# A change to a kernel

A Trainium2 kernel in raw Bass. Each change is traced through the code before it is run; then its result is given, and at the end why.

## The inputs

From the reference program:

~~~python
D_MODEL = 1024
BATCH = 1
SEQ = 256
DEPTH = 2
POOL_GROUPS = 4
POOL_GROUP_DIM = 64
POOL_WINDOWS = (2, 4, 8, 16)
POOL_DIM = POOL_GROUPS * POOL_GROUP_DIM
ATT_HEADS = 8
HEAD_DIM = 64
ATT_DIM = ATT_HEADS * HEAD_DIM
MOBA_BLOCK = 256
MOBA_TOPK = 3
MOBA_Q_CHUNK = 64
ROPE_THETA = 10000.0
SGU_GROUPS = 4
SGU_GROUP_DIM = 64
SGU_DIM = SGU_GROUPS * SGU_GROUP_DIM
SGU_CHUNK = 128
CONV_DIM = 256
CONV_WIDTH = 31
N_BRANCH = 4
FF_DIM = -(-8 * D_MODEL // (3 * 256)) * 256
IN_DIM = POOL_DIM + 3 * ATT_DIM + 2 * SGU_DIM + 2 * CONV_DIM
EPS = 1e-6
NEG = -1e30
kernel_name = 'hybrid_pool_moba_sgu_conv_gated_block'
_drawn_inputs = setup_inputs
def setup_inputs(seed: int = 0) -> dict:
    key = jax.random.key(seed)
    ks = jax.random.split(key, 32)
    L, D = DEPTH, D_MODEL
    def nrm(k, shape, scale):
        return jax.random.normal(k, shape, jnp.float32) * scale
    x = nrm(ks[0], (BATCH, SEQ, D), 1.0)
    positions = (jax.random.randint(ks[1], (BATCH, 1), 0, 1024) + jnp.arange(SEQ)[None, :]).astype(jnp.int32)
    return {
        'x': x,
        'positions': positions,
        'norm_mix_g': 1.0 + nrm(ks[2], (L, D), 0.05),
        'w_in': nrm(ks[3], (L, D, IN_DIM), D ** -0.5),
        'w_gate': nrm(ks[4], (L, D, N_BRANCH * D), D ** -0.5),
        'b_gate': nrm(ks[5], (L, N_BRANCH * D), 0.1),
        'pool_w': nrm(ks[6], (L, POOL_GROUPS, POOL_GROUP_DIM, POOL_GROUP_DIM), POOL_GROUP_DIM ** -0.5),
        'pool_scale': 1.0 + nrm(ks[7], (L, POOL_DIM), 0.1),
        'sgu_norm_g': 1.0 + nrm(ks[8], (L, SGU_DIM), 0.05),
        'sgu_norm_b': nrm(ks[9], (L, SGU_DIM), 0.02),
        'sgu_w': nrm(ks[10], (L, SGU_GROUPS, SGU_CHUNK, SGU_CHUNK), SGU_CHUNK ** -0.5),
        'sgu_b': 1.0 + nrm(ks[11], (L, SGU_GROUPS, SGU_CHUNK), 0.1),
        'conv_w': nrm(ks[12], (L, CONV_WIDTH, CONV_DIM), CONV_WIDTH ** -0.5),
        'conv_b': nrm(ks[13], (L, CONV_DIM), 0.02),
        'conv_norm_g': 1.0 + nrm(ks[14], (L, CONV_DIM), 0.05),
        'conv_norm_b': nrm(ks[15], (L, CONV_DIM), 0.02),
        'w_proj_a': nrm(ks[16], (L, POOL_DIM, D), POOL_DIM ** -0.5),
        'w_proj_b': nrm(ks[17], (L, ATT_DIM, D), ATT_DIM ** -0.5),
        'w_proj_c': nrm(ks[18], (L, SGU_DIM, D), SGU_DIM ** -0.5),
        'w_proj_d': nrm(ks[19], (L, CONV_DIM, D), CONV_DIM ** -0.5),
        'w_o': nrm(ks[20], (L, D, D), D ** -0.5),
        'norm_ffn_g': 1.0 + nrm(ks[21], (L, D), 0.05),
        'w_ffn_in': nrm(ks[22], (L, D, 2 * FF_DIM), D ** -0.5),
        'w_ffn_out': nrm(ks[23], (L, FF_DIM, D), FF_DIM ** -0.5),
        'final_norm_g': 1.0 + nrm(ks[24], (D,), 0.05),
    }
def setup_inputs(seed=0):
    import zlib
    import numpy as np
    out = dict(_drawn_inputs(seed))
    spreads = {}
    factors = {'sgu_norm_g': 3.877,
     'sgu_norm_b': 8.0,
     'conv_b': 3.351,
     'conv_norm_b': 6.914,
     'conv_norm_g': 3.013}
    for name, (base, spread) in spreads.items():
        noise = np.random.default_rng([zlib.crc32(name.encode()), seed]).standard_normal(out[name].shape)
        drawn = base * np.exp(spread * noise) if base else spread * noise
        out[name] = __import__('jax').numpy.asarray(drawn.astype(out[name].dtype))
    for name, factor in factors.items():
        out[name] = (out[name] * factor).astype(out[name].dtype)
    return out
~~~

## The kernel

This version passes the check below. Parts that the changes do not touch are left out, as marked.

~~~python
from contextlib import ExitStack
import numpy as np
import concourse.bass as bass
from concourse import mybir
ALU = mybir.AluOpType
ACT = mybir.ActivationFunctionType
AX = mybir.AxisListType
F32 = mybir.dt.float32
F32R = mybir.dt.float32r
BF16 = mybir.dt.bfloat16
I32 = mybir.dt.int32
P = 128
# ... lines 13 to 15 left out
HEAD_DIM = 64
ROPE_THETA = 10000.0
PAD = 16
RING = 3
UC = 256
W_IN_UNITS = (("q", 256), ("q", 512), ("k", 768), ("k", 1024), ("sgu_v", 2048), ("glu_gate", 2560),
# ... lines 22 to 74 left out
def build(nc, T, out, inv_freq, inv_count):
    L, D, IN_DIM = T["w_in"].shape
    S = T["x"].shape[1]
    FF = T["w_ffn_out"].shape[1]
    KT = D // P
    TT = S // P
# ... lines 81 to 84 left out
    with ExitStack() as ctx:
        def sb(name, shape, dt=F32):
            return ctx.enter_context(nc.sbuf_tensor(name, shape, dt))
        def sem(name):
            return ctx.enter_context(nc.semaphore(name))
        raw = [sb(f"raw{s}", [P, 8 * UC]) for s in range(RING)]
        w_hi = [sb(f"w_hi{s}", [P, 8 * UC], F32R) for s in range(RING)]
        w_lo = [sb(f"w_lo{s}", [P, 8 * UC], F32R) for s in range(RING)]
# ... lines 93 to 95 left out
        act_hi, act_lo = act2[:, :, 0, :], act2[:, :, 1, :]
# ... lines 97 to 131 left out
        gains = sb("gains", [P, 2 * L * KT])
# ... lines 133 to 142 left out
        ident = sb("ident", [P, P])
# ... lines 144 to 149 left out
        ifreq = sb("ifreq", [P, 1])
# ... lines 151 to 161 left out
        banks = ctx.enter_context(nc.psum_tensor("bank", [P, 8, 512], F32))
        bank = [banks[:, b, :] for b in range(8)]
        raw_full = [sem(f"raw_full{s}") for s in range(RING)]
        raw_claimed = sem("raw_claimed")
        swap_claimed = sem("swap_claimed")
        hi_ready = [sem(f"hi_ready{s}") for s in range(RING)]
        lo_ready = [sem(f"lo_ready{s}") for s in range(RING)]
        w_used = [sem(f"w_used{s}") for s in range(RING)]
# ... lines 170 to 195 left out
        act_hi_ready = sem("act_hi_ready")
        act_lo_ready = sem("act_lo_ready")
# ... lines 198 to 224 left out
        madd_done = sem("madd_done")
        ffhi_ready = sem("ffhi_ready")
        fflo_ready = sem("fflo_ready")
        mats_seen = sem("mats_seen")
        rows_in = [sem(f"rows_in{l}") for l in range(L)]
        mats_in = [sem(f"mats_in{l}") for l in range(L)]
        params_free = sem("params_free")
# ... lines 232 to 240 stand in the diff
        icnt_in = sem("icnt_in")
        gfin_in = sem("gfin_in")
        g_ready = sem("g_ready")
        pre_const = sem("pre_const")
        tail_chain = sem("tail_chain")
        ssq_ready = sem("ssq_ready")
        base_ready = sem("base_ready")
# ... lines 248 to 253 left out
        def free_at(l, b, what, after=False):
# ... lines 255 to 257 left out
        def kview(t):
            return t[:, :].rearrange("p (k n) -> p k n", n=UC)
        def wide(t):
            return t[:, :].rearrange("p (k n) -> p k n", n=D)
        def low(b):
            return bank[b][:, :].rearrange("p (f s) -> p f s", f=2)
        def conv_m(w):
            return (conv_p if w % 4 < 2 else conv_n)[:, w % 2, :]
        def across(t):
            return t[:, :].rearrange("p (k n) -> p k n", n=512)
        def quarter_of(owner, dp):
            return owner[:, dp % 2, 512 * (dp // 2):512 * (dp // 2) + 512]
        def gate_bias(branch, h):
# ... lines 271 to 276 stand in the diff
            return banks[:, b:b + 2, S:2 * S]
        x_nat = gates[:, 0:8, :].rearrange("p k s -> p (k s)").rearrange("p (t d) -> p t d", t=TT)
        g_fin = gates[:, 8:12, :].rearrange("p k s -> p (k s)")
        o_nat = gates[:, 16:24, :].rearrange("p k s -> p (k s)").rearrange("p (t d) -> p t d", t=TT)
        pos_i = gates[:, 8, :].bitcast(I32)
        posf, ang, turns = (gates[:, a:b, :] for a, b in ((9, 10), (10, 11), (11, 13)))
        junk = gates[:, 24:32, :].rearrange("p k s -> p (k s)").rearrange("p (h n) -> p h n", h=4)
        def load_x(queue, i):
            cs = slice(i * 2 * P, (i + 1) * 2 * P)
            queue.dma_start(x_nat[:, :, cs], T["x"][0].rearrange("(t p) d -> p t d", p=P)[:, :, cs])\
                .then_inc(x_in[i], 16)
        def load_quarter(queue, u, i):
            c0, ks = W_IN_UNITS[u][1], slice(2 * i, 2 * i + 2)
            queue.dma_start(kview(raw[u])[:, ks, :],
                            T["w_in"][0].rearrange("(k p) n -> p k n", p=P)[:, ks, c0:c0 + UC])\
                .then_inc(quarter_in[u][i] if i < 3 else raw_full[u], 16)
        def load_rows(queue, l):
            for name, (r0, k) in ROWS.items():
                src = T[name][l]
# ... lines 296 to 300 left out
        def load_mats(queue, l):
            queue.dma_start(ws_nat[:, :, :], T["sgu_w"][l].rearrange("g t s -> t g s")).then_inc(mats_in[l], 16)
            queue.dma_start(ln_g[:, :], T["sgu_norm_g"][l].partition_broadcast(P)).then_inc(mats_in[l], 16)
            queue.dma_start(ln_b[:, :], T["sgu_norm_b"][l].partition_broadcast(P)).then_inc(mats_in[l], 16)
            for g in range(4):
                half = slice(64 * (g % 2), 64 * (g % 2) + 64)
                queue.dma_start(sgu_bias[half, g // 2, :], T["sgu_b"][l, g].partition_broadcast(64))\
                    .then_inc(mats_in[l], 16)
                queue.dma_start(pool_w[half, g // 2, half], T["pool_w"][l, g]).then_inc(mats_in[l], 16)
# ... lines 310 to 314 left out
        def _(sp):
            def load(l, slot, use, src, n=UC):
                sp.wait_ge(lo_ready[slot], l * USES + use + 1)
                sp.sem_inc(raw_claimed, 1)
                sp.dma_start(raw[slot][:, :].rearrange("p (k n) -> p k n", n=n), src)\
                    .then_inc(raw_full[slot], 16)
            def swap(l, i):
                sp.wait_ge(bank_free[i], free_at(l, i, f"unit{i}", True))
                sp.sem_inc(swap_claimed, 1)
                src = qk[:, 2 * i:2 * i + 2, :]
                for half in range(2):
                    for head in range(2):
                        a, b = 64 * head + 32 * half, 64 * head + 32 * (1 - half)
                        sp.dma_start(swapped[a:a + 32, 2 * i:2 * i + 2, :], src[b:b + 32, :, :])\
                            .then_inc(swap_in[i], 16)
            def cols(w, l, c0):
                return w[l].rearrange("(k p) n -> p k n", p=P)[:, :, c0:c0 + UC]
            def part_k(w, l, kh, c0):
                return w[l].rearrange("(h k p) n -> h p k n", p=P, h=2)[kh, :, :, c0:c0 + 512]
            def load_bias(l, branch, h):
                if branch == 3:
                    buf, n = 2, 2 * 512
                    sp.wait_ge(s_done, (l + 1) * 2 * HP)
                else:
                    buf, n = h, 512
                    nth = GATE_BRANCH.index(branch)
                    if nth:
                        for u in (U_GATE + 4 * (nth - 1) + 2 * h, U_GATE + 4 * (nth - 1) + 2 * h + 1):
                            sp.wait_ge(bank_free[u % 4], free_at(l, u % 4, f"unit{u}", True))
                    elif h == 0:
                        sp.wait_ge(bank_free[2], free_at(l, 2, "unit6", True))
                    else:
                        sp.wait_ge(wst_done, l + 1)
                c0 = branch * D + 512 * h
                sp.dma_start(bias_bufs[buf][:, 0:n], T["b_gate"][l][c0:c0 + n].partition_broadcast(P))\
                    .then_inc(bias_in[buf], 16)
            def down(l, r0):
                return T["w_ffn_out"][l].rearrange("(j k p) n -> j p k n", p=P, k=2)[r0]
            def ffn_load(l, kind, j, slot, use):
                if kind == "G":
                    load(l, slot, use, T["w_ffn_in"][l].rearrange("(k p) (h j n) -> h j p k n", p=P, h=2, n=UC)[0, j])
                elif kind == "U":
                    load(l, slot, use, T["w_ffn_in"][l].rearrange("(k p) (h j n) -> h j p k n", p=P, h=2, n=UC)[1, j])
                else:
# ... lines 359 to 375 stand in the diff
                    if u in BIAS_LOADS:
                        load_bias(l, *BIAS_LOADS[u])
                    if u < U_GATE and W_IN_UNITS[u][0] in ("v0", "v1"):
                        load(l, slot, use, part_k(T["w_in"], l, u - 7, 1280), n=512)
                    elif u < U_GATE:
                        load(l, slot, use, cols(T["w_in"], l, W_IN_UNITS[u][1]))
                    elif gate_of(u):
                        branch, j = gate_of(u)
                        load(l, slot, use, part_k(T["w_gate"], l, j % 2, branch * D + j // 2 * 512), n=512)
                    elif u in (U_PROJ_A, U_PROJ_C, U_PROJ_D):
                        w = T["w_proj_" + {U_PROJ_A: "a", U_PROJ_C: "c", U_PROJ_D: "d"}[u]]
                        load(l, slot, use, w[l].rearrange("(k p) n -> p k n", p=P), n=D)
                    elif u < U_WO:
                        load(l, slot, use, T["w_proj_b"][l].rearrange("(j k p) n -> j p k n", p=P, k=2)[u - U_PROJ_B],
                             n=D)
                    else:
                        kh, c = divmod(u - U_WO, 2)
                        load(l, slot, use, part_k(T["w_o"], l, kh, c * 512), n=512)
                ffn_load(l, "G", 0, U_FFN % RING, U_FFN // RING)
                ffn_load(l, "U", 0, (U_FFN + 1) % RING, (U_FFN + 1) // RING)
                with sp.Fori(0, FF_ITERS) as it:
# ... lines 397 to 404 left out
            sp.wait_ge(x_ready, x_at(L, 0, -1))
            sp.dma_start(g_fin, T["final_norm_g"].partition_broadcast(P)).then_inc(gfin_in, 16)
            sp.wait_ge(out_act, 1)
            store(sp, 0)
            for t in range(TT):
                sp.wait_ge(out_dve, t + 1)
                store(sp, 2 + t)
            sp.wait_ge(out_done, 16 * 2 * TT)
        @block.gpsimd
        def _(pool):
            nc.gpsimd.memset(zeros[:, :], 0.0).then_inc(pre_const, 1)
            nc.gpsimd.memset(ident[:, :], 0.0).then_inc(pre_const, 1)
            pool.wait_ge(pre_const, 2)
            nc.gpsimd.affine_select(out=ident[:, :], in_=ident[:, :], compare_op=ALU.not_equal, fill=1.0,
                                    base=0, pattern=[[-1, P]], channel_multiplier=1).then_inc(pre_const, 1)
            nc.gpsimd.memset(ones[:, :], 1.0).then_inc(pre_const, 1)
            nc.gpsimd.memset(causal[:, :], 0.0)
            nc.gpsimd.memset(conv_h[:, :, :], 0.0)
            nc.gpsimd.memset(pool_w[:, :, :], 0.0)
            nc.gpsimd.memset(xa[:, :, 0:PAD], 0.0).then_inc(pre_const, 1)
            pool.wait_ge(pre_const, 5)
            nc.gpsimd.tensor_copy(ident16[:, :], ident[:, :])
            nc.gpsimd.affine_select(out=causal[:, :], in_=causal[:, :], compare_op=ALU.is_ge, fill=NEG,
# ... lines 428 to 434 stand in the diff
            n = [0]
            def link(l, ins):
                n[0] += 1
                ins.then_inc(pool_chain, 1)
                pool.wait_ge(pool_chain, n[0])
            def conv_taps2(l, w0, w1):
                for w in range(w0, w1):
                    pool.wait_ge(conv_mul, l * CW + w + 1)
                    tmp = conv_m(w)
                    if w == 0:
                        cb = ROWS["conv_b"][0] + 1
                        ins = nc.gpsimd.tensor_tensor(conv_a[:, 1, :], tmp, par[:, cb:cb + 1].to_broadcast([P, S]),
                                                      ALU.add)
                    else:
                        pool.wait_ge(conv_tap2, l * CW + w)
                        ins = nc.gpsimd.tensor_tensor(conv_a[:, 1, :], conv_a[:, 1, :], tmp, ALU.add)
                    ins.then_inc(conv_tap2, 1)
            for l in range(L):
# ... lines 453 to 463 left out
                link(l, nc.gpsimd.tensor_tensor(s2[:, :, 1:E], xa[:, :, 1:E], xa[:, :, 0:E - 1], ALU.add))
                link(l, nc.gpsimd.tensor_tensor(s4[:, :, 4:E], s2[:, :, 4:E], s2[:, :, 2:E - 2], ALU.add))
                link(l, nc.gpsimd.tensor_tensor(s8[:, 8:E], s4[:, 1, 8:E], s4[:, 1, 4:E - 4], ALU.add))
                link(l, nc.gpsimd.tensor_tensor(s16[:, 16:E], s8[:, 16:E], s8[:, 8:E - 8], ALU.add))
                for g, total in enumerate((s2[:, 0], s4[:, 0], s8, s16)):
                    half = slice(64 * (g % 2), 64 * (g % 2) + 64)
                    link(l, nc.gpsimd.tensor_tensor(pooled[half, g // 2, :], total[half, PAD:E],
                                                    icnt[half, g // 2, :], ALU.mult))
                nc.gpsimd.tensor_tensor(pooled[:, :, :], pooled[:, :, :], xa[:, :, PAD:E], ALU.subtract)\
                    .then_inc(pooled_ready, 1)
                conv_taps2(l, POOL_TAPS_FIRST, CW)
                for i in range(8):
                    dp = i % 4
                    b, which = (4 + dp, "C") if i < 4 else (dp, "B")
                    pool.wait_ge(bank_free[b], free_at(l, b, which, True))
                    m = gates[:, 2 * dp:2 * dp + 2, :].rearrange("p f s -> p (f s)")
                    nc.gpsimd.tensor_tensor(m, m, mtmp[:, i % 2, :], ALU.add).then_inc(madd_done, 1)
# ... lines 481 to 491 stand in the diff
                act.sem_inc(w_used[s], 1)
            for b in range(4):
                act.sem_inc(bank_free[b], 1)
            def copy(o, i):
                return nc.scalar.activation(o, i, ACT.Copy)
            def split(l, slot, use):
                act.wait_ge(raw_full[slot], (l * USES + use + 1) * 16)
                act.wait_ge(w_used[slot], l * USES + use + 1)
                copy(w_hi[slot][:, :], raw[slot][:, :]).then_inc(hi_ready[slot], 1)
            def xg_hi(l, n, i):
                act.wait_ge(x_ready, x_at(l, n, i))
                for f in range(2):
                    k = 2 * i + f
                    last = nc.scalar.activation(act_hi[:, k, :], x_res[:, k, :], ACT.Copy,
                                                scale=gains[:, l * KT + n * L * KT + k:l * KT + n * L * KT + k + 1])
                last.then_inc(act_hi_ready, 1)
# ... lines 508 to 511 left out
            def rms_copy(l, n):
                b, what = (6, "R1") if n == 0 else (7, "R2")
                act.wait_ge(rms_done, l * 2 + (n + 1))
                copy(rms_b[:, 0, :], bank[b][:, 0:S]).then_inc(bank_free[b], 1)
            def unit_done(l, u):
                act.wait_ge(w_used[u % RING], l * USES + (u // RING + 2))
            def evac(l, u):
                b = u % 4
                if u < 4:
                    unit_done(l, u)
                    copy(qk[:, 2 * u:2 * u + 2, :], low(b)).then_inc(bank_free[b], 1)
                elif u == 4:
                    unit_done(l, u)
                    act.wait_ge(diag_ready, l * 2 + 1)
                    for t in range(TT):
                        last = nc.scalar.activation(zv[:, t, :], low(b)[:, t, :], ACT.Gelu_apprx_tanh,
                                                    scale=rms_t[:, t:t + 1])
# ... lines 529 to 534 left out
                elif u == 5:
                    act.wait_ge(bank_free[b], free_at(l, b, "unit5", True))
                    nc.scalar.activation(glu_t[:, :, :], glu_t[:, :, :], ACT.Tanh, scale=0.5).then_inc(glu_ready, 1)
# ... lines 538 to 547 left out
                elif u in (U_GATE_D + 2, U_WO):
                    for i in (0, 1) if u < U_WO else (2, 3):
                        act.wait_ge(mt_done, l * 4 + i + 1)
                        copy(y_hi[:, 2 * i:2 * i + 2, :], low(4 + i)).then_inc(act_hi_ready, 1)
# ... lines 552 to 566 left out
            def misc(l, u):
# ... lines 568 to 584 left out
                if u == 7:
                    act.wait_ge(wst_done, l + 1)
                    copy(wsT[:, :, :], bank[6][:, :].rearrange("p (g s) -> p g s", g=4)).then_inc(bank_free[6], 1)
# ... lines 588 to 596 left out
                if u - 1 in ATT:
                    hp = ATT.index(u - 1)
                    act.wait_ge(rden_ready, l * HP + hp + 1)
                    for i in range(2):
                        for q, (a, b) in enumerate(((0, P), (P, 3 * P))):
                            c = 2 * q + i
                            last = nc.scalar.activation(probs[:, i, a:b], probs[:, i, a:b], ACT.Copy,
                                                        scale=rden[:, c:c + 1])
                    last.then_inc(probs_ready, 1)
                if u - 2 in ATT:
                    hp = ATT.index(u - 2)
                    for i in range(2):
                        act.wait_ge(pt_done, l * 2 * HP + 2 * hp + i + 1)
                        copy(probsT[:, i, :], bank[6 + i][:, 0:3 * P]).then_inc(bank_free[6 + i], 1)
                if u - 3 in ATT:
                    hp = ATT.index(u - 3)
                    act.wait_ge(pv_done, l * HP + hp + 1)
                    copy(y_hi[:, 2 + hp, :], bank[6][:, 0:S]).then_inc(yhi_ready, 1)
                if u == 14:
                    act.wait_ge(yc_ready, l + 1)
                    copy(y_hi[:, 6:8, :], yc_f).then_inc(yhi_ready, 1)
                if u == 16:
                    act.wait_ge(pool_done, l + 1)
                    for f in range(2):
                        c = ROWS["pool_scale"][0] + f
                        last = nc.scalar.activation(ya_f[:, f, :], bank[7][:, f * S:(f + 1) * S], ACT.Copy,
                                                    scale=par[:, c:c + 1])
                    last.then_inc(bank_free[7], 1)
                    act.wait_ge(bank_free[7], free_at(l, 7, "pool", True))
                    copy(y_hi[:, 0:2, :], ya_f).then_inc(yhi_ready, 1)
                if u == 22:
                    act.wait_ge(ct2_done, l + 1)
                    for f in range(2):
                        last = nc.scalar.activation(yd_f[:, f, :], bank[5][:, f * S:(f + 1) * S], ACT.Identity,
                                                    scale=half_cn[:, f:f + 1], bias=half_cn[:, 2 + f:3 + f])
# ... lines 632 to 634 left out
                if u == 24:
                    act.wait_ge(yd_ready, l + 1)
                    copy(y_hi[:, 8:10, :], yd_f[:, :, :]).then_inc(yhi_ready, 1)
                if u in ACT_TAPS:
                    w0 = sum(ACT_TAPS[v] for v in ACT_TAPS if v < u)
                    for w in range(w0, w0 + ACT_TAPS[u]):
# ... lines 641 to 646 left out
                        nc.scalar.activation(conv_m(w), src, ACT.Copy, scale=par[:, c:c + 1])\
                            .then_inc(conv_mul, 1)
            def ffn_corr(l, slot, use, j, up, first=False):
# ... lines 650 to 653 left out
                copy(o[:, 0, :], c[:, 0, :])
                act.wait_ge(w_used[slot], l * USES + (use + 2))
                copy(o[:, 1, :], c[:, 1, :]).then_inc(corr_copied, 1)
# ... lines 657 to 659 left out
            def ffn_hi(l, even, j):
                act.wait_ge(ffa_ready, l * FF_STEPS + (j + 1))
                copy(ff_hi[:, 0 if even else 1, :, :], ff_a).then_inc(ffhi_ready, 1)
            def quarter(u, i):
                act.wait_ge(quarter_in[u][i] if i < 3 else raw_full[u], 16)
                act.wait_ge(w_used[u], 1)
                copy(kview(w_hi[u])[:, 2 * i:2 * i + 2, :], kview(raw[u])[:, 2 * i:2 * i + 2, :])\
                    .then_inc(quarter_hi[u] if i < 3 else hi_ready[u], 1)
            def first_x(i):
# ... lines 669 to 676 stand in the diff
            act.wait_ge(gains_ready, 1)
            first_x(0)
            first_x(1)
            quarter(0, 1)
            for i in (2, 3):
                quarter(0, i)
# ... lines 683 to 689 stand in the diff
                for i in range(4):
                    act.wait_ge(act_lo_ready, i + 1)
                    nc.scalar.activation(sq[:, 2 * i:2 * i + 2, :], low(4 + i), ACT.Square).then_inc(sq_done, 1)
                keep_x(3)
            first_norm()
            for l in range(L):
                if l > 0:
                    split(l, 0, 0)
# ... lines 698 to 700 left out
                    split(l, 1, 0)
# ... lines 702 to 705 left out
                    split(l, 2, 0)
                for u in range(U_FFN):
# ... lines 708 to 710 left out
                    if not urgent:
                        split(l, (u + 3) % RING, (u + 3) // RING)
                    evac(l, u)
                    misc(l, u)
                    if urgent:
                        split(l, (u + 3) % RING, (u + 3) // RING)
                ffn_corr(l, U_FFN % RING, U_FFN // RING, 0, False, True)
                split(l, (U_FFN + 3) % RING, (U_FFN + 3) // RING)
# ... lines 719 to 738 left out
            def last_square(n):
# ... lines 740 to 742 left out
                else:
                    act.wait_ge(w_used[(UNITS - 1) % RING], L * USES + 1)
                nc.scalar.activation(junk[:, dp, :], bank[4 + dp][:, :], ACT.Square, accum_out=ssq[:, dp:dp + 1])\
                    .then_inc(ssq_ready, 1)
            def root(t):
                act.wait_ge(ssq_ready, 2 * t + 2)
                act.wait_ge(base_ready, t + 1)
                nc.scalar.activation(st[:, 4 + t:5 + t], ssq[:, 2 + t:3 + t], ACT.Sqrt, scale=1.0 / D,
                                     bias=st[:, t:t + 1]).then_inc(root_ready, 1)
            def scaled_half(t):
# ... lines 753 to 755 left out
                nc.scalar.activation(o, o, ACT.Copy, scale=st[:, 2 + t:3 + t]).then_inc(out_act, 1)
# ... lines 757 to 767 left out
        def _(pe):
# ... lines 769 to 772 left out
            def weights(l, slot, use):
                pe.wait_ge(lo_ready[slot], l * USES + use + 2)
            def bank_wait(l, b, what):
                pe.wait_ge(bank_free[b], free_at(l, b, what))
            def unit(l, slot, b, a_hi=act_hi, a_lo=act_lo):
                hi, lo = kview(w_hi[slot]), kview(w_lo[slot])
                for f in range(2):
                    fs = slice(f * P, f * P + P)
                    for k in range(KT):
# ... lines 782 to 799 stand in the diff
                for t in range(TT):
                    ts = slice(t * P, t * P + P)
                    for k in range(KT):
                        o = low(b)[:, t, :]
                        nc.tensor.matmul(o, act_hi[:, k, ts], hi[:, k, :], start=(k == 0), stop=False)
                        nc.tensor.matmul(o, act_hi[:, k, ts], lo[:, k, :], start=False, stop=False)
                        last = nc.tensor.matmul(o, act_lo[:, k, ts], hi[:, k, :], start=False, stop=(k == KT - 1))
                last.then_inc(w_used[slot], 1)
            def unit_tokens(slot, half, out_banks, tile=None):
                hi, lo = across(w_hi[slot]), across(w_lo[slot])
                for t in range(TT):
                    ts, o = slice(t * P, t * P + P), bank[out_banks[t]][:, :]
                    for k in range(4):
                        kk = 4 * half + k
                        nc.tensor.matmul(o, act_hi[:, kk, ts], hi[:, k, :], start=(kk == 0), stop=False)
                        nc.tensor.matmul(o, act_hi[:, kk, ts], lo[:, k, :], start=False, stop=False)
                        last = nc.tensor.matmul(o, act_lo[:, kk, ts], hi[:, k, :], start=False, stop=(kk == KT - 1))
                    if tile is not None and half == 1 and t == 0:
                        last.then_inc(tile, 1)
                last.then_inc(w_used[slot], 1)
            def unit_wo(slot, kh, c):
                hi, lo = across(w_hi[slot]), across(w_lo[slot])
                for f in range(4):
                    fs = slice(f * P, f * P + P)
                    for k in range(4):
                        kk = 4 * kh + k
                        last = mm3(low(2 * c + f // 2)[:, f % 2, :], hi[:, k, fs], lo[:, k, fs], y_hi[:, kk, :],
# ... lines 827 to 829 left out
                last.then_inc(w_used[slot], 1)
            def proj_rows(slot, b0, in_hi, in_lo, first, last_k, done=None, order=range(4), free=None):
                hi, lo = wide(w_hi[slot]), wide(w_lo[slot])
# ... lines 833 to 845 left out
                last.then_inc(w_used[slot], 1)
            def merged_turn(l, h):
                pe.wait_ge(merged_ready, l * 4 + 2 * h + 2)
                for j in range(2):
                    b = 4 + 2 * h + j
                    bank_wait(l, b, "T")
# ... lines 852 to 857 left out
            def ffn_half(slot, b, f, ks):
                hi, lo, fs = kview(w_hi[slot]), kview(w_lo[slot]), slice(f * P, f * P + P)
# ... lines 860 to 865 left out
            def unit_rows(slot, e, last_k, done=None):
                hi, lo = wide(w_hi[slot]), wide(w_lo[slot])
# ... lines 868 to 875 left out
                last.then_inc(w_used[slot], 1)
# ... lines 877 to 891 left out
            def misc(l, u):
# ... lines 893 to 938 left out
                if u == 13:
# ... lines 940 to 942 left out
                    for g in range(4):
                        for t in range(TT):
                            c0 = (g // 2) * S + t * P
# ... lines 946 to 948 left out
                if u - 3 in ATT:
                    hp = ATT.index(u - 3)
                    for i in range(2):
                        pe.wait_ge(bank_free[6 + i], free_at(l, 6 + i, f"PT{hp}", True))
                        o = bank[6][64 * i:64 * i + 64, :]
                        c0 = (2 * hp + i) * HEAD_DIM
# ... lines 955 to 966 left out
                if u == 21:
# ... lines 968 to 970 left out
                    for t in range(TT):
                        for f in range(2):
                            last = nc.tensor.transpose(bank[5][:, t * 256 + f * P:t * 256 + (f + 1) * P],
                                                       conv_a[:, f, t * P:(t + 1) * P], ident[:, :])
                    last.then_inc(ct1_done, 1)
                if u == 22:
                    bank_wait(l, 5, "cT2")
                    pe.wait_ge(bank_free[5], free_at(l, 5, "cT1", True))
                    for t in range(TT):
                        for f in range(2):
                            last = nc.tensor.transpose(bank[5][:, f * S + t * P:f * S + (t + 1) * P],
                                                       conv_n[:, t, f * P:(f + 1) * P], ident[:, :])
                    last.then_inc(ct2_done, 1)
            def ffn_in(l, slot, use, b, j):
# ... lines 985 to 987 left out
                ffn_half(slot, b, 1, range(KT)).then_inc(w_used[slot], 1)
# ... lines 989 to 999 left out
                                        U_PROJ_B + 1: ("B", 4, 0, 2), U_PROJ_D: ("D", 8, 4, 3)}[u]
                pe.wait_ge(ylo_ready, l * 3 + ready)
                first, complete = u != U_PROJ_B + 1, u != U_PROJ_B
                proj_rows(u % RING, b0, y_hi[:, k0:k0 + 2, :], y_lo[:, k0:k0 + 2, :], first, complete, done=pj_done if complete and which != "D" else None,
                          order=ORDER_A if which == "A" else range(4), free=(l, which) if first else None)
            def warm(n):
                for _ in range(n):
# ... lines 1007 to 1031 stand in the diff
            pe.wait_ge(gains_ready, 1)
# ... lines 1033 to 1039 stand in the diff
            for l in range(L):
                for u in range(U_WO):
                    if l == 0 and u < 2:
                        if u == 1:
                            for i in range(4):
                                last = quarter(1, i)
                            last.then_inc(w_used[1], 1)
# ... lines 1047 to 1049 left out
                    if u == 7:
                        for t in range(TT):
                            bank_wait(l, V_BANK[t], f"unit{7 + t}")
                    elif gate_of(u):
                        branch, h, nth, bt = pair_of(u)
                        if gate_of(u)[1] % 2 == 0:
                            for t in range(TT):
# ... lines 1057 to 1061 left out
                    elif u < N_IN and W_IN_UNITS[u][0] in ("v0", "v1"):
# ... lines 1063 to 1065 left out
                    elif u < N_IN and W_IN_UNITS[u][0] == "sgu_v":
# ... lines 1067 to 1074 left out
                for j in range(4):
                    u, (kh, c) = U_WO + j, divmod(j, 2)
                    weights(l, u % RING, u // RING)
                    pe.wait_ge(act_lo_ready, l * 12 + (4 + 2 * kh + 2))
# ... lines 1079 to 1087 left out
                for i in range(2):
                    pe.wait_ge(act_lo_ready, l * 12 + (8 + i + 1))
# ... lines 1090 to 1096 left out
                pe.wait_ge(act_lo_ready, l * 12 + (8 + 2 + 1))
# ... lines 1098 to 1100 left out
                pe.wait_ge(act_lo_ready, l * 12 + (8 + 3 + 1))
                ffn_half(g, 0, 0, (6, 7)).then_inc(half_done, 1)
                ffn_half(g, 0, 1, (6, 7)).then_inc(w_used[g], 1)
# ... lines 1104 to 1107 left out
                ffn_half(up, 2, 1, (6, 7)).then_inc(w_used[up], 1)
# ... lines 1109 to 1111 left out
                for dp in range(4) if l < L - 1 else TURN_ORDER:
                    b = 4 + dp
                    pe.wait_ge(bank_free[b], free_at(l, b, {4: "stat2", 7: "R2"}.get(b, "T"), True))
# ... lines 1115 to 1134 left out
        def _(dve):
            dve.sem_inc(lo_ready[0], 1)
# ... lines 1137 to 1160 left out
            def split(l, slot, use):
                dve.wait_ge(hi_ready[slot], l * USES + use + 1)
                V.tensor_tensor(w_lo[slot][:, :], raw[slot][:, :], w_hi[slot][:, :].bitcast(F32), ALU.subtract)\
                    .then_inc(lo_ready[slot], 1)
            def x_update(l, n, i):
                xv = x_res[:, 2 * i:2 * i + 2, :]
                if n == 0:
                    V.tensor_tensor(xv, low(4 + i), xv, ALU.add).then_inc(x_ready, 1)
                else:
                    V.scalar_tensor_tensor(xv, low(i), 0.5, xv, ALU.mult, ALU.add).then_inc(x_ready, 1)
            def y_wait(l, i):
                if i < 3:
                    dve.wait_ge(ydp_done, (l - 1) * 3 + (i + 1))
                else:
                    dve.wait_ge(w_used[(UNITS - 1) % RING], l * USES + 1)
            def xg_lo(l, n, i):
                dve.wait_ge(act_hi_ready, l * 12 + (8 * n + i + 1))
# ... lines 1178 to 1182 left out
                last.then_inc(act_lo_ready, 1)
            def square_sum(l, n, i):
                dve.wait_ge(sq_done, l * 8 + (4 * n + i + 1))
                link(l, V.tensor_tensor(sq[:, 0:2, :], sq[:, 0:2, :], sq[:, 2 * i:2 * i + 2, :], ALU.add))
                if i == 3:
                    V.tensor_tensor(sq[:, 0, :], sq[:, 0, :], sq[:, 1, :], ALU.add).then_inc(ssum_ready, 1)
            def norm_scale(l, n):
                b, what = (7, "stat1") if n == 0 else (4, "stat2")
                dve.wait_ge(stat_done, l * 2 + (n + 1))
                V.tensor_scalar(st[:, 0:2], bank[b][:, 0:2], 1.0 / D, EPS, ALU.mult, ALU.add).then_inc(bank_free[b], 1)
# ... lines 1193 to 1199 left out
            def unit_done(l, u):
                dve.wait_ge(w_used[u % RING], l * USES + (u // RING + 2))
# ... lines 1202 to 1204 left out
            def conv_taps(l, w0, w1):
                for w in range(w0, w1):
# ... lines 1207 to 1212 left out
                    else:
                        dve.wait_ge(conv_tap, l * CW + w)
                        ins = V.scalar_tensor_tensor(conv_a[:, 0, :], src, par[:, c:c + 1], conv_a[:, 0, :],
                                                     ALU.mult, ALU.add)
                    ins.then_inc(conv_tap, 1)
            def misc(l, u):
                rope = 4 if l == 0 else 3
                if rope <= u < rope + 4:
# ... lines 1221 to 1230 left out
                    V.tensor_tensor(dst, dst, r, ALU.add).then_inc(rope_ready, 1)
# ... lines 1232 to 1251 left out
                if u == 8:
# ... lines 1253 to 1265 left out
                    V.tensor_tensor(zv[:, :, :], zv[:, :, :],
                                    ln_b[:, :].unsqueeze(1).to_broadcast([P, TT, 256]), ALU.add).then_inc(vn_ready, 1)
# ... lines 1268 to 1391 left out
            def merge_d(l, i):
# ... lines 1393 to 1396 left out
                V.tensor_tensor(m, m, g, ALU.add).then_inc(merged_ready, 1)
            def merged_lo(l, i):
                dve.wait_ge(act_hi_ready, l * 12 + (4 + i + 1))
                V.tensor_tensor(y_lo[:, 2 * i:2 * i + 2, :], low(4 + i), y_hi[:, 2 * i:2 * i + 2, :].bitcast(F32),
                                ALU.subtract).then_inc(act_lo_ready, 1)
                dve.wait_ge(act_lo_ready, l * 12 + (4 + i + 1))
                dve.sem_inc(bank_free[4 + i], 1)
            def ffn_gate(l, slot, use, j, first=False):
                dve.wait_ge(w_used[slot], l * USES + (use + 2))
                dve.wait_ge(corr_copied, l * 2 * FF_STEPS + (2 * j + 1))
                V.tensor_tensor(ff_g, ff_g, main(0), ALU.add).then_inc(bank_free[0], 1)
# ... lines 1408 to 1411 left out
            def ffn_up(l, slot, use, j, first=False):
                dve.wait_ge(silu_done, l * FF_STEPS + (j + 1))
                V.tensor_tensor(ff_g, ff_g, rms_b[:, :, :].to_broadcast([P, 2, S]), ALU.mult).then_inc(ffs_ready, 1)
                dve.wait_ge(w_used[slot], l * USES + (use + 2))
                dve.wait_ge(corr_copied, l * 2 * FF_STEPS + (2 * j + 2))
                V.tensor_tensor(ff_u, ff_u, main(2), ALU.add).then_inc(bank_free[2], 1)
# ... lines 1418 to 1422 left out
            def ffn_lo(l, even, j):
                e = 0 if even else 1
                dve.wait_ge(ffhi_ready, l * FF_STEPS + (j + 1))
                V.tensor_tensor(ff_lo[:, e, :, :], ff_a, ff_hi[:, e, :, :].bitcast(F32), ALU.subtract)\
                    .then_inc(fflo_ready, 1)
            dve.wait_ge(pre_pe, 1)
            V.tensor_copy(gains[:, 0:L * KT], bank[0][:, 0:L * KT]).then_inc(gains_ready, 1)
            dve.wait_ge(gains_ready, 1)
            def quarter(u, i):
                if i < 3:
                    dve.wait_ge(quarter_hi[u], i + 1)
                else:
                    dve.wait_ge(hi_ready[u], 1)
                ks = slice(2 * i, 2 * i + 2)
                V.tensor_tensor(kview(w_lo[u])[:, ks, :], kview(raw[u])[:, ks, :], kview(w_hi[u])[:, ks, :].bitcast(F32),
                                ALU.subtract).then_inc(quarter_lo[u] if i < 3 else lo_ready[u], 1)
            magic = 1.5 * 2.0 ** 23
            turn = [0]
            def chain(ins):
                turn[0] += 1
# ... lines 1443 to 1454 stand in the diff
            quarter(0, 1)
            for i in (2, 3):
                quarter(0, i)
# ... lines 1458 to 1472 stand in the diff
                c3 = float(np.float32(2 * np.pi - c1 - c2))
                rest = ang.to_broadcast([P, 2, S])
                for c in (c1, c2, c3):
                    chain(V.scalar_tensor_tensor(angles[:, :, :], turns, -c, rest, ALU.mult, ALU.add))
                    rest = angles[:, :, :]
# ... lines 1478 to 1484 stand in the diff
                if l > 0:
                    split(l, 0, 0)
                    for i in range(4):
                        y_wait(l, i)
                        x_update(l, 0, i)
                        if i >= 1:
                            xg_lo(l, 0, i - 1)
                    xg_lo(l, 0, 3)
                    split(l, 1, 0)
                    for i in range(1, 4):
                        square_sum(l, 0, i)
                    split(l, 2, 0)
                for u in range(U_FFN):
# ... lines 1498 to 1503 left out
                    if u != U_WO + 2:
                        split(l, (u + 3) % RING, (u + 3) // RING)
                norm_scale(l, 1)
                ffn_gate(l, U_FFN % RING, U_FFN // RING, 0, True)
                split(l, (U_FFN + 3) % RING, (U_FFN + 3) // RING)
                ffn_up(l, (U_FFN + 1) % RING, (U_FFN + 1) // RING, 0, True)
                ffn_lo(l, True, 0)
                def ffn_unit(l, base_u, use0, it, c):
                    ahead = c + 2
                    split(l, (base_u + ahead) % RING, use0 + ((base_u + ahead) // RING - base_u // RING))
# ... lines 1514 to 1535 left out
            def base(t):
                V.tensor_scalar(st[:, t:t + 1], ssq[:, t:t + 1], 1.0 / D, EPS, ALU.mult, ALU.add).then_inc(base_ready, 1)
# ... lines 1538 to 1562 left out
def kernel(**inputs):
# ... lines 1564 to 1568 left out
    arrays, T = {}, {}
    for name in _INS:
        a = _np.ascontiguousarray(inputs[name])
        arrays[f"in_{name}"] = a
        T[name] = nc.dram_tensor(f"in_{name}", a.shape, _mybir.dt.from_np(a.dtype), kind="ExternalInput").ap()
    S = inputs["x"].shape[1]
# ... lines 1575 to 1589 left out
~~~

## The check

Each version is built for the chip and then run in the instruction-level simulator with its race detector on. The run must end, and the outputs must be finite and agree with the reference within bounds. A version can fail by a data race, a semaphore race, a deadlock, NaN or inf, wrong values, a read of memory that it has not written, or a refusal by the build. The simulator fills memory that was never written with NaN and refuses most reads of bytes that still belong to an earlier tile.

## Change 1, to the kernel above

~~~diff
--- before.py
+++ after.py
@@ -232,9 +232,14 @@
         dve_chain = sem("dve_chain")
         pool_chain = sem("pool_chain")
         x_in = [sem(f"x_in{i}") for i in range(4)]
+        half_in = sem("half_in")
+        half_hi = sem("half_hi")
+        turned_again = sem("turned_again")
         gain_in = sem("gain_in")
         ffn_gain_in = sem("ffn_gain_in")
         gains_ready = sem("gains_ready")
+        first_hi = sem("first_hi")
+        first_lo = sem("first_lo")
         pos_in = sem("pos_in")
         ifreq_in = sem("ifreq_in")
         turns_chain = sem("turns_chain")
@@ -271,6 +276,8 @@
             return bias_bufs[2][:, 512 * h:512 * h + 512] if branch == 3 else bias_bufs[h]
         def merged(dp):
             return gates[:, 2 * dp:2 * dp + 2, :].rearrange("p f s -> p (f s)")
+        def first_turned(k):
+            return low(1)[:, 0, :] if k == 1 else low(4 + k // 2)[:, k % 2, :]
         def main(b):
             return banks[:, b:b + 2, 0:S]
         def corr(b):
@@ -359,17 +366,21 @@
                     load(l, slot, use, down(l, j), n=D)
             load_quarter(sp, 0, 0)
             load_x(sp, 1)
-            load_quarter(sp, 0, 2)
+            load_quarter(sp, 0, 1)
             load_x(sp, 3)
             load_quarter(sp, 0, 3)
             for i in range(4):
                 load_quarter(sp, 1, i)
+            c0, w_rows = W_IN_UNITS[2][1], T["w_in"][0].rearrange("(k p) n -> p k n", p=P)
+            for h, landed in enumerate((half_in, raw_full[2])):
+                ks = slice(4 * h, 4 * h + 4)
+                sp.dma_start(kview(raw[2])[:, ks, :], w_rows[:, ks, c0:c0 + UC]).then_inc(landed, 16)
             sp.dma_start(pos_i, T["positions"].to_broadcast([P, S])).then_inc(pos_in, 16)
             sp.dma_start(ifreq[:, :], inv_freq).then_inc(ifreq_in, 16)
             for l in range(L):
                 for u in range(U_FFN):
                     slot, use = u % RING, u // RING
-                    if l == 0 and u < 2:
+                    if l == 0 and u < 3:
                         continue
                     if 6 <= u <= 9:
                         swap(l, u - 6)
@@ -428,7 +439,9 @@
                                     base=0, pattern=[[-1, P]], channel_multiplier=1).then_inc(pre_const, 1)
             pool.sem_inc(madd_done, 1)
             pool.wait_ge(params_free, 1)
+            pool.wait_ge(raw_full[2], 16)
             load_rows(pool, 0)
+            pool.wait_ge(raw_full[0], 16 * 2)
             pool.dma_start(icnt[:, :, :], inv_count).then_inc(icnt_in, 16)
             pool.dma_start(gain_rows[FFN_GAINS:FFN_GAINS + L * KT, :], T["norm_ffn_g"].rearrange("l (r p) -> (l r) p", p=P))\
                 .then_inc(ffn_gain_in, 16)
@@ -481,11 +494,11 @@
             assert n[0] == L * POOL_CHAIN_PER_LAYER
         @block.scalar
         def _(act):
-            load_x(act, 0)
             act.dma_start(gain_rows[0:L * KT, :], T["norm_mix_g"].rearrange("l (r p) -> (l r) p", p=P))\
                 .then_inc(gain_in, 16)
+            load_x(act, 0)
             load_x(act, 2)
-            load_quarter(act, 0, 1)
+            load_quarter(act, 0, 2)
             for s in (1, 2):
                 act.sem_inc(lo_ready[s], 1)
             for s in range(RING):
@@ -669,8 +682,19 @@
                 act.wait_ge(xt_done, i + 1)
                 for f in range(2):
                     k = 2 * i + f
-                    last = nc.scalar.activation(act_hi[:, k, :], low(4 + i)[:, f, :], ACT.Copy, scale=gains[:, k:k + 1])
+                    if k == 1:
+                        act.wait_ge(turned_again, 1)
+                    last = nc.scalar.activation(act_hi[:, k, :], first_turned(k), ACT.Copy, scale=gains[:, k:k + 1])
+                    if k == 0:
+                        last.then_inc(first_hi, 1)
                 last.then_inc(act_hi_ready, 1)
+            def unit2_halves():
+                hi = kview(w_hi[2])
+                act.wait_ge(half_in, 16)
+                act.wait_ge(w_used[2], 1)
+                copy(hi[:, 0:4, :], kview(raw[2])[:, 0:4, :]).then_inc(half_hi, 1)
+                act.wait_ge(raw_full[2], 16)
+                copy(hi[:, 4:8, :], kview(raw[2])[:, 4:8, :]).then_inc(hi_ready[2], 1)
             act.wait_ge(pre_const, 4)
             copy(junk[:, 0, 0:1], ones[:, 0:1])
             quarter(0, 0)
@@ -683,7 +707,7 @@
                 first_x(i)
             for i in range(4):
                 quarter(1, i)
-            split(0, 2, 0)
+            unit2_halves()
             def keep_x(i):
                 copy(x_res[:, 2 * i:2 * i + 2, :], low(4 + i)).then_inc(bank_free[4 + i], 1)
             def first_norm():
@@ -782,18 +806,18 @@
                         last = mm3(low(b)[:, f, :], hi[:, k, fs], lo[:, k, fs], a_hi[:, k, :], a_lo[:, k, :],
                                    k == 0, k == KT - 1)
                 last.then_inc(w_used[slot], 1)
-            def unit_pair(slot, b, i, a_hi=act_hi, a_lo=act_lo):
+            def unit_pair(slot, b, ks, a_hi=act_hi, a_lo=act_lo):
                 hi, lo = kview(w_hi[slot]), kview(w_lo[slot])
                 for f in range(2):
                     fs = slice(f * P, f * P + P)
-                    for k in (2 * i, 2 * i + 1):
+                    for k in ks:
                         last = mm3(low(b)[:, f, :], hi[:, k, fs], lo[:, k, fs], a_hi[:, k, :], a_lo[:, k, :],
                                    k == 0 and f == 0, k == KT - 1, skip=True)
                 return last
             def unit_early(slot, b, ready):
                 for i in range(KT // 2):
                     pe.wait_ge(act_lo_ready, ready + (i + 1))
-                    last = unit_pair(slot, b, i)
+                    last = unit_pair(slot, b, (2 * i, 2 * i + 1))
                 last.then_inc(w_used[slot], 1)
             def unit_natural(slot, b):
                 hi, lo = kview(w_hi[slot]), kview(w_lo[slot])
@@ -1007,25 +1031,35 @@
                     nc.tensor.matmul(bank[3][:, 0:P], zeros[:, :], zeros[:, :], start=True, stop=True)
             def first_x(i):
                 pe.wait_ge(x_in[i], 16)
-                for f in range(2):
+                for f in (1, 0):
                     for t in range(TT):
                         k = 2 * i + f
                         last = nc.tensor.transpose(low(4 + i)[:, f, t * P:(t + 1) * P], x_nat[:, t, k * P:(k + 1) * P],
                                                    ident[:, :])
                 last.then_inc(xt_done, 1)
+                if i == 0:
+                    for t in range(TT):
+                        last = nc.tensor.transpose(first_turned(1)[:, t * P:(t + 1) * P], x_nat[:, t, P:2 * P],
+                                                   ident[:, :])
+                    last.then_inc(turned_again, 1)
             def quarter(u, i):
                 if i < 3:
                     pe.wait_ge(quarter_lo[u], i + 1)
                 else:
                     weights(0, u, 0)
-                return unit_pair(u, u, i)
+                if (u, i) == (0, 0):
+                    pe.wait_ge(first_lo, 1)
+                    unit_pair(0, 0, (0,))
+                    pe.wait_ge(act_lo_ready, 1)
+                    return unit_pair(0, 0, (1,))
+                return unit_pair(u, u, (2 * i, 2 * i + 1))
             pe.wait_ge(pre_const, 1)
             warm(34)
             pe.wait_ge(pre_const, 3)
-            first_x(0)
             pe.wait_ge(gain_in, 16)
             nc.tensor.transpose(bank[0][:, 0:L * KT], gain_rows[0:L * KT, :], ident[0:L * KT, 0:L * KT])\
                 .then_inc(pre_pe, 1)
+            first_x(0)
             first_x(1)
             first_x(2)
             warm(12)
@@ -1033,7 +1067,8 @@
             for i in range(4):
                 if i == 1:
                     first_x(3)
-                pe.wait_ge(act_lo_ready, i + 1)
+                if i > 0:
+                    pe.wait_ge(act_lo_ready, i + 1)
                 last = quarter(0, i)
             last.then_inc(w_used[0], 1)
             pe.wait_ge(pre_const, 6)
@@ -1443,12 +1478,24 @@
                 ins.then_inc(turns_chain, 1)
                 dve.wait_ge(turns_chain, turn[0])
             def first_x(i):
-                dve.wait_ge(act_hi_ready, i + 1)
                 for f in range(2):
                     k = 2 * i + f
-                    last = V.scalar_tensor_tensor(act_lo[:, k, :], low(4 + i)[:, f, :], gains[:, k:k + 1],
+                    if k == 0:
+                        dve.wait_ge(first_hi, 1)
+                    else:
+                        dve.wait_ge(act_hi_ready, i + 1)
+                    last = V.scalar_tensor_tensor(act_lo[:, k, :], first_turned(k), gains[:, k:k + 1],
                                                   act_hi[:, k, :].bitcast(F32), ALU.mult, ALU.subtract)
+                    if k == 0:
+                        last.then_inc(first_lo, 1)
                 last.then_inc(act_lo_ready, 1)
+            def unit2_halves():
+                hi, lo, whole = kview(w_hi[2]), kview(w_lo[2]), kview(raw[2])
+                dve.wait_ge(half_hi, 1)
+                V.tensor_tensor(lo[:, 0:4, :], whole[:, 0:4, :], hi[:, 0:4, :].bitcast(F32), ALU.subtract)
+                dve.wait_ge(hi_ready[2], 1)
+                V.tensor_tensor(lo[:, 4:8, :], whole[:, 4:8, :], hi[:, 4:8, :].bitcast(F32), ALU.subtract)\
+                    .then_inc(lo_ready[2], 1)
             quarter(0, 0)
             first_x(0)
             first_x(1)
@@ -1458,15 +1505,6 @@
                 first_x(i)
             for i in range(4):
                 quarter(1, i)
-            dve.wait_ge(pos_in, 16)
-            chain(V.tensor_copy(posf[:, 0, :], pos_i))
-            dve.wait_ge(ifreq_in, 16)
-            chain(V.tensor_scalar(ang[:, 0, :], posf[:, 0, :], ifreq[:, 0:1], None, ALU.mult))
-            V.tensor_scalar(turns[:, 0, :], ang[:, 0, :], 1.0 / (2 * np.pi), None, ALU.mult)
-            chain(V.tensor_scalar(turns[:, 1, :], ang[:, 0, :], 1.0 / (2 * np.pi), 0.25, ALU.mult, ALU.add))
-            chain(V.tensor_scalar(turns, turns, magic, None, ALU.add))
-            chain(V.tensor_scalar(turns, turns, magic, None, ALU.subtract))
-            dve.wait_ge(pre_const, 6)
             def reduce_angles():
                 c1 = 6.28125
                 c2 = float(np.float32(np.round((2 * np.pi - c1) * 2 ** 20) / 2 ** 20))
@@ -1478,7 +1516,16 @@
                 chain(V.tensor_scalar(angles[:, 0, :], angles[:, 0, :], 3.1415925, -3.1415925, ALU.min, ALU.max))
                 chain(V.tensor_scalar(angles[:, 1, :], angles[:, 1, :], 0.5 * np.pi, 3.1415925, ALU.add, ALU.min))
                 V.tensor_scalar(angles[:, 1, :], angles[:, 1, :], -3.1415925, None, ALU.max).then_inc(angles_ready, 1)
-            split(0, 2, 0)
+            unit2_halves()
+            dve.wait_ge(pos_in, 16)
+            chain(V.tensor_copy(posf[:, 0, :], pos_i))
+            dve.wait_ge(ifreq_in, 16)
+            chain(V.tensor_scalar(ang[:, 0, :], posf[:, 0, :], ifreq[:, 0:1], None, ALU.mult))
+            V.tensor_scalar(turns[:, 0, :], ang[:, 0, :], 1.0 / (2 * np.pi), None, ALU.mult)
+            chain(V.tensor_scalar(turns[:, 1, :], ang[:, 0, :], 1.0 / (2 * np.pi), 0.25, ALU.mult, ALU.add))
+            chain(V.tensor_scalar(turns, turns, magic, None, ALU.add))
+            chain(V.tensor_scalar(turns, turns, magic, None, ALU.subtract))
+            dve.wait_ge(pre_const, 6)
             for i in range(1, 4):
                 square_sum(0, 0, i)
             for l in range(L):
~~~

### Trace

1. Inventory of the diff, in its order.
   - New semaphores `half_in`, `half_hi`, `turned_again`, `first_hi`, `first_lo`; helper `first_turned(k)`: bank 1 columns 0:256 for k=1, else banks 4 to 7.
   - SP: loads quarter (0,1) instead of (0,2); loads unit 2 in two halves before `pos_i`; skips `u < 3` at layer 0.
   - Pool: waits `raw_full[2]` ≥ 16 and `raw_full[0]` ≥ 32.
   - ACT queue: gains DMA first, then x 0, x 2, quarter (0,2).
   - ACT: `first_x` split by k; `unit2_halves` replaces `split(0, 2, 0)`.
   - PE: `unit_pair` takes `ks`; `first_x` runs f=1 then 0, with a second turn of k=1 into bank 1; `quarter(0,0)` in two parts; gains transpose first.
   - DVE: the same `first_x` and `unit2_halves`; the position chain moves after unit 2.

2. Quarter loads. `load_quarter` increments `quarter_in[u][i] if i < 3 else raw_full[u]`, one semaphore per quarter. SP issues 0,1,3 and ACT issues 2 of unit 0: each quarter exactly once, with no shared count. The consumers wait on the semaphore of their own i, so a changed queue order cannot deliver wrong bytes.

3. Unit 2 halves. h=0 writes raw[2] k 0:4 and increments `half_in`; h=1 writes k 4:8 and increments `raw_full[2]`. The column is `W_IN_UNITS[2][1]` = 768, the one `cols` would take. Could one count be filled by the other DMA? The Trainium skill's DMA page warns that two in-flight DMAs sharing a semaphore are unsafe; here they have separate ones. ACT waits `half_in` 16, `w_used[2]` ≥ 1 (its own `sem_inc`), copies k 0:4, waits `raw_full[2]` 16, copies k 4:8, and sets `hi_ready[2]` = 1. DVE waits `half_hi` 1, subtracts k 0:4, waits `hi_ready[2]` 1, subtracts k 4:8, and takes `lo_ready[2]` from 1 (ACT's `sem_inc`) to 2. PE `weights(0,2,0)` needs 2. SP's next slot 2 load, u=5, use 1, waits `lo_ready[2]` ≥ 2, so raw[2] is not overwritten early. Its `raw_full[2]` reaches 32, which ACT's `split(0,2,1)` expects. The first DVE subtract has no increment of its own; the later one on the strict FIFO Vector queue covers it.

4. What goes away with the skipped u=2. `load` also held `sp.wait_ge(lo_ready[2], 1)`, which was met by ACT's initial `sem_inc` and protected no prior printed read of raw[2]. It also held `sp.sem_inc(raw_claimed, 1)`. Every count of `raw_claimed` is now one lower. Its waiters, if it has any, are in left-out lines. A threshold unchanged there would be met one load later, and only a wait for the very last claim or a tight cycle would block. This cannot be settled from the printed lines. `BIAS_LOADS` is hidden too: might it have key 2? Every `load_bias` waits for something produced after unit 2 (`unit6`, `wst_done`, gate units, `s_done`), and SP would stop on it before loading unit 2, so a key of 2 would have hung the passing version.

5. Pool waits: a cycle? `raw_full[2]` ≥ 16 depends only on SP's unconditional DMAs. `raw_full[0]` ≥ 32 needs SP u=3, slot 0 use 1, waiting `lo_ready[0]` ≥ 2: 1 from `dve.sem_inc` plus DVE `quarter(0,3)`. That DVE point needs x, gains, ACT's quarter copies and PE `first_x(3)`. PE's needs up to there are `pre_const` 3, `gain_in`, `x_in`, `gains_ready`, `quarter_lo[0]` 1, `first_lo` and `act_lo_ready` 1. Pool gives `pre_const` up to 6 before these waits, or at least its first five by printed lines preceding them and the sixth on the affine_select just above. Nothing gated on `icnt_in`, `rows_in` or `ffn_gain_in` stands in that chain. The two raw_full[0] DMAs are serialized by `lo_ready`, so 32 can only mean both landed.

6. Gains first on PE. `pre_const` 3 means ident is complete; `gain_in` 16 means the rows are in. The transpose writes bank 0 columns 0:16, and DVE waits `pre_pe`, copies, and increments `gains_ready`. PE waits `gains_ready` before `quarter(0,0)` writes bank 0. In between PE writes banks 4, 1, 5, 6 and the warm-up bank 3, so none meets DVE in bank 0.

7. `first_x(0)` in numbers. PE writes bank 4 f=1, then f=0, `xt_done` 1, then bank 1 columns 0:256, `turned_again` 1. ACT waits `xt_done` 1, reads bank 4 f=0, `first_hi` 1; waits `turned_again` 1, reads bank 1, `act_hi_ready` 1. DVE waits `first_hi`, reads bank 4 (ACT may be in bank 1), `first_lo` 1; waits `act_hi_ready` 1, reads bank 1 (ACT moves to bank 5), `act_lo_ready` 1. The PSUM page says two engines on one bank × quadrant collide, reads included; no pair here shares a bank. The f=1 copy in bank 4 is still present for Square and `keep_x`. For i=1: k=2 and 3 both wait `act_hi_ready` 2, as earlier; i=3 waits 4.

8. Later readers of bank 4: ACT's Square waits `act_lo_ready` ≥ 1, which comes after both DVE operations of i=0. Ordered.

9. Bank 1 reuse. Unit 1's first matmul comes after `quarter_lo[1]` ≥ 1, and DVE reaches `quarter(1,0)` only after all its `first_x`. ACT's bank 1 read precedes `act_hi_ready` 1, which DVE waited on. The first matmul, k=0 f=0, has start=True and clears the whole bank's bits, so f=1 overwrites and the transposed x does not leak into the sum.

10. `quarter(0,0)`. PE waits `quarter_lo[0]` 1 and `first_lo` 1, then runs k=0 for f=0 (start) and f=1 (bits clear, overwrite). Does k=1 restart anything? Its start is `k == 0 and f == 0` = False, so it accumulates in both halves. It waits `act_lo_ready` 1. act_hi k=0 is covered through `first_hi`. Then i=1: `act_lo_ready` 2, `quarter_lo[0]` 2, k=2,3; i=3 gives stop at k=7, and `w_used[0]` is incremented once. `unit_early` passes `(2 * i, 2 * i + 1)`, the same pairs; both printed callers match the new signature.

11. DVE's moved chain. `posf`, `ang`, `turns` and `pos_i` lie in gates 8 to 12, clear of `x_nat` at 0:8. The `turns_chain` numbering is made by `chain` in program order, unchanged, and `reduce_angles` is only defined before it. `unit2_halves` needs ACT's unit 2 copies, which follow ACT's `quarter(1, i)` and wait for nothing from the position chain. The `pre_const` 6 wait still precedes `square_sum`.

12. Weighing. No fault found in the printed lines. The riskiest new access is the second turn of x into bank 1, read by ACT and DVE and then overwritten by unit 1; `pe.wait_ge(quarter_lo[u], i + 1)` together with DVE's `act_hi_ready` wait closes it. What stays open is the `raw_claimed` count in unseen lines, with a hang as the most likely form should it matter. The forecast is a pass.

Verdict before the run: it passes the check (chance of passing: 84 in 100).

### Result

The version passed the check.

## Why change 1 passed

A near version failed with a data race:

~~~text
PsumBankConflict: PSUM bank conflict (core 0): DVE READ(bank) and the earlier Activation READ(bank) both use PSUM bank 4, partitions 0-31, and nothing orders them: the earlier instruction is Activation instruction #8 and engine DVE is only synchronized with Activation instructions through #7.
Prior Instruction I-889 : ACT Activation out=[dt.float32r@act2_set+512:[[4096, 128], [1, 256]]] in=[dt.float32@bank_set+2304:[[4096, 128], [1, 256]], 0, dt.float32@gains_set+1:[[32, 128], [1, 1]], 0] func=ActivationFunctionType.Copy  update:S[act_hi_ready]++1
[cut]
~~~

From that version to this one:

~~~diff
--- before.py
+++ after.py
@@ -235,4 +235,5 @@
         half_in = sem("half_in")
         half_hi = sem("half_hi")
+        turned_again = sem("turned_again")
         gain_in = sem("gain_in")
         ffn_gain_in = sem("ffn_gain_in")
@@ -276,4 +277,6 @@
         def merged(dp):
             return gates[:, 2 * dp:2 * dp + 2, :].rearrange("p f s -> p (f s)")
+        def first_turned(k):
+            return low(1)[:, 0, :] if k == 1 else low(4 + k // 2)[:, k % 2, :]
         def main(b):
             return banks[:, b:b + 2, 0:S]
@@ -680,5 +683,7 @@
                 for f in range(2):
                     k = 2 * i + f
-                    last = nc.scalar.activation(act_hi[:, k, :], low(4 + i)[:, f, :], ACT.Copy, scale=gains[:, k:k + 1])
+                    if k == 1:
+                        act.wait_ge(turned_again, 1)
+                    last = nc.scalar.activation(act_hi[:, k, :], first_turned(k), ACT.Copy, scale=gains[:, k:k + 1])
                     if k == 0:
                         last.then_inc(first_hi, 1)
@@ -1027,5 +1032,5 @@
             def first_x(i):
                 pe.wait_ge(x_in[i], 16)
-                for f in range(2):
+                for f in (1, 0):
                     for t in range(TT):
                         k = 2 * i + f
@@ -1033,4 +1038,9 @@
                                                    ident[:, :])
                 last.then_inc(xt_done, 1)
+                if i == 0:
+                    for t in range(TT):
+                        last = nc.tensor.transpose(first_turned(1)[:, t * P:(t + 1) * P], x_nat[:, t, P:2 * P],
+                                                   ident[:, :])
+                    last.then_inc(turned_again, 1)
             def quarter(u, i):
                 if i < 3:
@@ -1475,5 +1485,5 @@
                     else:
                         dve.wait_ge(act_hi_ready, i + 1)
-                    last = V.scalar_tensor_tensor(act_lo[:, k, :], low(4 + i)[:, f, :], gains[:, k:k + 1],
+                    last = V.scalar_tensor_tensor(act_lo[:, k, :], first_turned(k), gains[:, k:k + 1],
                                                   act_hi[:, k, :].bitcast(F32), ALU.mult, ALU.subtract)
                     if k == 0:
~~~

The weakest place is the first x pair, where ACT and DVE now overlap. `first_hi` lets DVE compute `act_lo` for k=0 from bank 4 while ACT goes on to k=1. `first_turned(k)` keeps the two apart by returning `low(1)[:, 0, :]` for k=1. PE turns k=1 a second time into bank 1, ACT reads it after `act.wait_ge(turned_again, 1)`, and DVE reads it after `act_hi_ready` 1, when ACT has finished with it.

The near version read `low(4 + i)[:, f, :]` for both halves. Its message names the ACT Copy at `bank_set+2304` (4·512 + 256, so k=1 in bank 4) with `update:S[act_hi_ready]++1`. DVE was synchronized only through Activation #7, likely the k=0 copy that raises `first_hi`, so the DVE reader is likely k=0 of `first_x(0)`.

The deciding rule is in the message and in the PSUM page: two engines may not use one bank and quadrant unordered, even for two reads of different columns.

Bank 1 is then safe to reuse. Unit 1's first matmul waits for `quarter_lo[1]`, which DVE raises only after all its `first_x` calls, and start at k=0, f=0 clears the bank's bits.

On a chip. No chip run of this version is shown, and a pass in the simulator leaves that open.

The trace in hindsight. The forecast was right. Step 7 decided it: it walked banks 4, 1 and 5 for each ACT and DVE read and applied the rule that reads collide too. Step 9 closed the reuse of bank 1. One detail of step 5 is false: ACT and DVE both run `quarter(0, i)` before `first_x(i)` for i=2 and 3, so DVE's `quarter(0,3)` needs PE only through `first_x(2)`, not `first_x(3)`, and so not `first_lo` or `act_lo_ready` 1 either. The real chain is shorter than the one traced, so the conclusion of no cycle is not weakened. Step 4 left any `raw_claimed` thresholds open; the pass shows that one claim fewer blocks nothing and breaks no check in the simulator. Its remark that every `load_bias` wait is produced after unit 2 leans on unprinted lines for `wst_done` and `BIAS_LOADS`. Step 5's claim that nothing in the chain waits on the later Pool loads also leans on left-out lines; the run finished, so no such cycle exists.

To carry over. When a two-part handoff from PSUM gets an earlier semaphore for its first part, check whether the producer's next read and the consumer's first read share a bank and quadrant; different columns and read against read do not make it safe.
